# A change to a kernel

A Trainium2 kernel in Tile. Each change is traced through the code before it is run; then its result is given, and at the end why.

## The inputs

From the reference program:

~~~python
D_MODEL = 2048
BATCH = 1
SEQ = 256
DEPTH = 1
CHUNK = 64
HEAD_DIM = 128
MIX_WIDTH = D_MODEL
N_HEADS_FOX = MIX_WIDTH // (2 * HEAD_DIM)
N_HEADS_SB = MIX_WIDTH // (2 * HEAD_DIM)
WIDTH_FOX = N_HEADS_FOX * HEAD_DIM
WIDTH_SB = N_HEADS_SB * HEAD_DIM
IN_COLS = 3 * WIDTH_FOX + N_HEADS_FOX + 3 * WIDTH_SB
D_FF = ((8 * D_MODEL // 3 + 255) // 256) * 256
CONV_WIDTH = 3
Q_BLOCK = 128
EPS = 1e-6
kernel_name = "fox_stickbreak_hybrid_convffn"
_drawn_inputs = setup_inputs
def setup_inputs(seed: int = 0) -> dict:
    key = jax.random.key(seed)
    ks = jax.random.split(key, 14)
    nrm = jax.random.normal
    f32 = jnp.float32
    return {
        "x": nrm(ks[0], (BATCH, SEQ, D_MODEL), f32),
        "attn_norm": 1.0 + 0.02 * nrm(ks[1], (DEPTH, D_MODEL), f32),
        "w_in": nrm(ks[2], (DEPTH, D_MODEL, IN_COLS), f32) * D_MODEL ** -0.5,
        "b_forget": 3.0 + 0.5 * nrm(ks[3], (DEPTH, N_HEADS_FOX), f32),
        "q_norm": 1.0 + 0.02 * nrm(ks[4], (DEPTH, HEAD_DIM), f32),
        "k_norm": 1.0 + 0.02 * nrm(ks[5], (DEPTH, HEAD_DIM), f32),
        "out_norm_fox": 1.0 + 0.02 * nrm(ks[6], (DEPTH, WIDTH_FOX), f32),
        "out_norm_sb": 1.0 + 0.02 * nrm(ks[7], (DEPTH, WIDTH_SB), f32),
        "w_out": nrm(ks[8], (DEPTH, MIX_WIDTH, D_MODEL), f32) * MIX_WIDTH ** -0.5,
        "ffn_norm": 1.0 + 0.02 * nrm(ks[9], (DEPTH, D_MODEL), f32),
        "w_up": nrm(ks[10], (DEPTH, D_MODEL, 2 * D_FF), f32) * D_MODEL ** -0.5,
        "conv_w": nrm(ks[11], (DEPTH, CONV_WIDTH, 2 * D_FF), f32) * CONV_WIDTH ** -0.5,
        "conv_b": 0.02 * nrm(ks[12], (DEPTH, 2 * D_FF), f32),
        "w_down": nrm(ks[13], (DEPTH, D_FF, D_MODEL), f32) * D_FF ** -0.5,
    }
def setup_inputs(seed=0):
    import zlib
    import numpy as np
    out = dict(_drawn_inputs(seed))
    spreads = {}
    factors = {'q_norm': 6.291,
     'k_norm': 5.396,
     'out_norm_fox': 5.074,
     'out_norm_sb': 5.313,
     'ffn_norm': 4.844,
     'conv_b': 5.169}
    for name, (base, spread) in spreads.items():
        noise = np.random.default_rng([zlib.crc32(name.encode()), seed]).standard_normal(out[name].shape)
        drawn = base * np.exp(spread * noise) if base else spread * noise
        out[name] = __import__('jax').numpy.asarray(drawn.astype(out[name].dtype))
    for name, factor in factors.items():
        out[name] = (out[name] * factor).astype(out[name].dtype)
    return out
~~~

## The kernel

This version passes the check below.

~~~python
from collections import deque
from contextlib import ExitStack, nullcontext
import concourse.bass as bass
import concourse.tile as tile
from concourse import mybir
from concourse._compat import with_exitstack
F32 = mybir.dt.float32
F32R = mybir.dt.float32r
AF = mybir.ActivationFunctionType
ALU = mybir.AluOpType
AX = mybir.AxisListType
P = 128
D = 2048
S = 256
NT = S // P
KT = D // P
HD = 128
NH = 8
WF = NH * HD
IN_COLS = 6 * WF + NH
DFF = 5632
NFT = DFF // P
EPS = 1e-6
BIG = -1.0e30
QSCALE = HD ** -0.5
C_ID, C_TRI, C_ONE = (P * i for i in range(3))
C_MF = 3 * P
C_MS, C_NTRI, C_NONE = (C_MF + P * i for i in range(1, 4))
C_COLS = C_MF + 4 * P
AHEAD = 200
WINDOW = 2
FFN_PARTS = [(max(f, 0), f + 8) for f in range(-4, NFT - 4, 8)]
@with_exitstack
def hybrid_layer(
    ctx: ExitStack,
    tc: tile.TileContext,
    x: bass.AP,
    attn_norm: bass.AP,
    w_in: bass.AP,
    b_forget: bass.AP,
    q_norm: bass.AP,
    k_norm: bass.AP,
    out_norm_fox: bass.AP,
    out_norm_sb: bass.AP,
    w_out: bass.AP,
    ffn_norm: bass.AP,
    w_up: bass.AP,
    conv_w: bass.AP,
    conv_b: bass.AP,
    w_down: bass.AP,
    cst: bass.AP,
    out: bass.AP,
):
    nc = tc.nc
    act, dve = nc.scalar, nc.vector
    xf = x.rearrange("b s d -> (b s) d")
    of = out.rearrange("b s d -> (b s) d")
    wi, wo, wu, wd = w_in[0], w_out[0], w_up[0], w_down[0]
    const = ctx.enter_context(tc.tile_pool(name="const", bufs=1))
    big = ctx.enter_context(tc.tile_pool(name="big", bufs=1))
    small = ctx.enter_context(tc.tile_pool(name="small", bufs=4))
    psa = ctx.enter_context(tc.tile_pool(name="psa", bufs=2, space=bass.MemoryType.PSUM))
    psb = ctx.enter_context(tc.tile_pool(name="psb", bufs=2, space=bass.MemoryType.PSUM))
    def f32(t):
        return t.bitcast(F32)
    NC2 = 2 * NFT
    cs = const.tile([P, C_MF], F32, name="cs")
    prow = const.tile([50, P], F32, name="prow")
    bf = const.tile([P, NH], F32, name="bf")
    x2 = big.tile([P, NT, D], F32, name="x2", tag="x2")
    xt = [x2[:, t, :] for t in range(NT)]
    xp = xf.rearrange("(t p) d -> p t d", p=P)
    def load_x(k, n):
        nc.sync.dma_start(x2[:, :, k * P : (k + n) * P], xp[:, :, k * P : (k + n) * P])
    ident = cs[:, C_ID : C_ID + P]
    tri = cs[:, C_TRI : C_TRI + P]
    ones = cs[:, C_ONE : C_ONE + P]
    def load_parameters(masks):
        r0 = KT
        for src, n in (
            (ffn_norm, KT), (out_norm_fox, NH), (out_norm_sb, NH), (q_norm, 1), (k_norm, 1)
        ):
            nc.sync.dma_start(prow[r0 : r0 + n, :], src[0].rearrange("(n p) -> n p", p=P))
            r0 += n
        nc.sync.dma_start(cs[:, P:], cst[:, P:C_MF])
        nc.sync.dma_start(masks, cst[:, C_MF:])
        nc.sync.dma_start(bf, b_forget.to_broadcast([P, NH]))
    def rsqrt(out_, ss, scale, n):
        a = small.tile([P, n], F32, name="rs_a", tag=f"rs_a{n}")
        y = small.tile([P, n], F32, name="rs_y", tag=f"rs_y{n}")
        u = small.tile([P, n], F32, name="rs_u", tag=f"rs_u{n}")
        dve.tensor_scalar(a, ss, scale, EPS, op0=ALU.mult, op1=ALU.add)
        act.activation(y, a, AF.Ln)
        act.activation(y, y, AF.Exp, scale=-0.5)
        dve.tensor_tensor(u, a, y, op=ALU.mult)
        dve.tensor_tensor(u, u, y, op=ALU.mult)
        dve.tensor_scalar(u, u, -0.5, 1.5, op0=ALU.mult, op1=ALU.add)
        dve.tensor_tensor(out_, y, u, op=ALU.mult)
    pcol = const.tile([P, 50], F32, name="pcol")
    ga = const.tile([P, KT], F32, name="ga")
    g_ffn = pcol[:, KT : 2 * KT]
    g_fox, g_sb = pcol[:, 2 * KT : 2 * KT + NH], pcol[:, 2 * KT + NH : 2 * KT + 2 * NH]
    g_q, g_k = pcol[:, 48:49], pcol[:, 49:50]
    def columns(dst, rows, n):
        pp = psb.tile([P, 512], F32, name="pp", tag="t")
        nc.tensor.transpose(pp[:, :n], rows, ident[:n, :n])
        dve.tensor_copy(dst, pp[:, :n])
    hT = big.tile([P, KT, 2, S], F32R, name="hT")
    def transposed_split(k, g, n=2):
        ps = psb.tile([P, 2, S], F32, name="ps_x", tag="t")
        for j in range(n):
            for t in range(NT):
                nc.tensor.transpose(
                    ps[:, j, t * P : (t + 1) * P], xt[t][:, (k + j) * P : (k + j + 1) * P], ident
                )
        for j in range(n):
            i = k + j
            act.activation(hT[:, i, 0, :], ps[:, j, :], AF.Identity, scale=g[:, i : i + 1])
        for j in range(n):
            i = k + j
            dve.scalar_tensor_tensor(
                hT[:, i, 1, :], ps[:, j, :], g[:, i : i + 1], f32(hT[:, i, 0, :]),
                op0=ALU.mult, op1=ALU.subtract,
            )
    def sums_of_squares(ss, c, tiles=range(NT)):
        for t in tiles:
            junk = late.tile([P, 512], F32, name="junk", tag="raw", bufs=4)
            act.activation(junk, xt[t][:, c * 512 : (c + 1) * 512], AF.Square, accum_out=ss[:, t, c : c + 1])
    def token_factors(ss, n, diagonal=True):
        rstd = const.tile([P, NT], F32, name=f"rstd{n}")
        ssum = small.tile([P, NT], F32, name="ssum", tag="ssum")
        dve.tensor_reduce(ssum, ss, axis=AX.X, op=ALU.add)
        rsqrt(rstd, ssum, 1.0 / D, NT)
        dg = []
        for t in range(NT if diagonal else 0):
            dg.append(small.tile([P, P], F32, name="dg", tag="dg", bufs=2))
            dve.tensor_scalar(dg[t], ident, rstd[:, t : t + 1], None, op0=ALU.mult)
        return rstd, dg
    def in_every_partition(dg, n, pool):
        R = pool.tile([P, S], F32, name=f"R{n}")
        pr = psb.tile([P, S], F32, name="pr", tag="t")
        for t in range(NT):
            nc.tensor.matmul(pr[:, t * P : (t + 1) * P], ones, dg[t], start=t == 0, stop=t == NT - 1)
        dve.tensor_copy(R, pr)
        return R
    waiting = deque()
    def step():
        for g in list(waiting)[:WINDOW]:
            if next(g, g) is g:
                waiting.remove(g)
    def finish():
        while waiting:
            step()
    def load(src):
        raw = wraw.tile([P, 2048], F32, name="w_raw", tag="w_raw")
        a, b = src.shape[1:]
        nc.sync.dma_start(raw[:, : a * b].rearrange("p (a b) -> p a b", a=a), src)
        return raw
    def split(raw, a, b):
        hi = whi.tile([P, 2048], F32R, name="w_hi", tag="w_hi")
        lo = wlo.tile([P, 2048], F32R, name="w_lo", tag="w_lo")
        n = a * b
        act.copy(hi[:, :n], raw[:, :n])
        dve.tensor_tensor(lo[:, :n], raw[:, :n], f32(hi[:, :n]), op=ALU.subtract)
        return (
            hi[:, :n].rearrange("p (a b) -> p a b", a=a),
            lo[:, :n].rearrange("p (a b) -> p a b", a=a),
        )
    def weights(src, a, b):
        with tc.high_priority(offset=AHEAD):
            return split(load(src), a, b)
    def rows_of(w, k0, n, c0, cols):
        return w[k0 * P : (k0 + n) * P, c0 : c0 + cols].rearrange("(k p) c -> p k c", p=P)
    def in_three(accs, parts, n, lhs, starts, stops, more=False):
        hi, lo = parts
        order = [(i, l, hi) for i in range(n) for l in range(2)] + [(i, 0, lo) for i in range(n)]
        for j, (i, l, r) in enumerate(order):
            for t, o in enumerate(accs):
                nc.tensor.matmul(
                    o, lhs(i, l, t), r[:, i, :], start=starts and j == 0,
                    stop=stops and j == 3 * n - 1, skip_group_check=more,
                )
    def of_half(h, part, t):
        return h[:, part, t * P : (t + 1) * P]
    def token_major(lhs, w, k0, nk, c0, cols):
        acc = psa.tile([P, NT, 512], F32, name="acc", tag="acc")
        for k in range(0, nk, 4):
            parts = weights(rows_of(w, k0 + k, 4, c0, cols), 4, cols)
            in_three(
                [acc[:, t, :cols] for t in range(NT)], parts, 4,
                lambda i, part, t: of_half(lhs(k + i), part, t), k == 0, k + 4 == nk,
            )
            step()
        return acc
    def from_features(acc, parts, kh, n=8):
        hi, lo = parts
        for i0 in range(0, 8, n):
            for i in range(i0, i0 + n):
                k = 8 * kh + i
                for j in range(2):
                    nc.tensor.matmul(
                        acc[:, j, :], hi[:, i, j * P : (j + 1) * P],
                        hT[:, k].rearrange("p a b -> p (a b)"), start=k == 0, stop=False,
                    )
            for i in range(i0, i0 + n):
                k = 8 * kh + i
                for j in range(2):
                    nc.tensor.matmul(
                        acc[:, j, S:], lo[:, i, j * P : (j + 1) * P], hT[:, k, 0, :],
                        start=False, stop=k == KT - 1,
                    )
    def feature_major(w, c0, pool, tag):
        acc = pool.tile([P, 2, 512], F32, name="pu", tag=tag)
        for kh in range(2):
            from_features(acc, weights(rows_of(w, 8 * kh, 8, c0, 2 * P), 8, 2 * P), kh)
            step()
        return acc
    def summed(pool, acc, tag, **kw):
        t2 = pool.tile([P, 2, S], F32, name="t2", tag=tag, **kw)
        with tc.high_priority(offset=2 * AHEAD):
            act.copy(t2, acc[:, :, S:])
            dve.tensor_tensor(t2, acc[:, :, :S], t2, op=ALU.add)
        return t2
    with ExitStack() as actx:
        at = actx.enter_context(tc.tile_pool(name="at", bufs=1))
        pss = actx.enter_context(tc.tile_pool(name="pss", bufs=2, space=bass.MemoryType.PSUM))
        tmp = actx.enter_context(tc.tile_pool(name="tmp", bufs=2))
        wraw = actx.enter_context(tc.tile_pool(name="wraw", bufs=3))
        whi = actx.enter_context(tc.tile_pool(name="whi", bufs=2))
        wlo = actx.enter_context(tc.tile_pool(name="wlo", bufs=2))
        late = actx.enter_context(tc.tile_pool(name="late", bufs=1))
        def project(c0, cols):
            return token_major(lambda k: hT[:, k], wi, 0, KT, c0, cols)
        def scaled(dst, ps, t):
            act.activation(dst, ps, AF.Identity, scale=rstd1[:, t : t + 1])
        def to_heads(dst, rows, t, scale):
            ps = psb.tile([P, 4, P], F32, name="ps_h", tag="t")
            for h in range(4):
                nc.tensor.transpose(ps[:, h, :], rows[:, h * HD : (h + 1) * HD], ident)
            full, hi, lo = dst[t]
            for o in (full, hi):
                if o is not None:
                    act.activation(o, ps, AF.Identity, scale=scale)
            if lo is not None:
                dve.scalar_tensor_tensor(lo, ps, scale, f32(hi), op0=ALU.mult, op1=ALU.subtract)
        def fox_rows(acc, dst, g, steps=2):
            rows = []
            for t in range(NT):
                raw = late.tile([P, 512], F32, name="raw", tag="raw", bufs=4)
                scaled(raw, acc[:, t, :], t)
                rows.append(raw)
            for t in range(NT):
                raw = rows[t]
                r3 = raw.rearrange("p (h d) -> p h d", h=4)
                sq = late.tile([P, 512], F32, name="sq", tag="raw", bufs=4)
                dve.tensor_tensor(sq, raw, raw, op=ALU.mult)
                ss = small.tile([P, 4], F32, name="ss", tag="ss")
                dve.tensor_reduce(ss, sq.rearrange("p (h d) -> p h d", h=4), axis=AX.X, op=ALU.add)
                r = small.tile([P, 4], F32, name="r", tag="r")
                rsqrt(r, ss, 1.0 / HD, 4)
                dve.tensor_tensor(r3, r3, r.unsqueeze(2).to_broadcast([P, 4, HD]), op=ALU.mult)
            for _ in range(steps):
                yield
            for t in range(NT):
                to_heads(dst, rows[t], t, g)
                yield
        oT = [late.tile([P, 2, S], F32R, name=f"oT{h}") for h in range(NH)]
        vA_low = late.tile([P, WF], F32R, name="vA_low", tag="two_heads")
        done = []
        ssq = [late.tile([P, S], F32, name=f"ssq{i}") for i in range(2)]
        def attended(po, h, g, group):
            if len(done) == NH:
                two = late.tile([P, 2, 2, S], F32R, name="oT89", tag="two_heads")
                oT.extend([two[:, 0], two[:, 1]])
                oT.extend(late.tile([P, 2, S], F32R, name=f"oT{i}") for i in range(NH + 2, 2 * NH - 4))
                oT.extend(hT[:, KT - 4 + i] for i in range(4))
            done.append(group * NH + h)
            assert done[-1] == len(done) - 1
            o = oT[group * NH + h]
            act.activation(o[:, 0, :], po, AF.Identity, scale=g[:, h : h + 1])
            dve.scalar_tensor_tensor(
                o[:, 1, :], po, g[:, h : h + 1], f32(o[:, 0, :]), op0=ALU.mult, op1=ALU.subtract
            )
            if h == 0:
                act.activation(ssq[group], po, AF.Square)
            else:
                sq = tmp.tile([P, S], F32, name="osq", tag="t1", bufs=3)
                act.activation(sq, po, AF.Square)
                dve.tensor_tensor(ssq[group], ssq[group], sq, op=ALU.add)
        zeros = at.tile([P, S], mybir.dt.bfloat16, name="zeros")
        dve.memset(zeros, 0.0)
        nc.gpsimd.memset(ident, 0.0)
        nc.gpsimd.affine_select(
            ident, ident, pattern=[[-1, P]], base=0, channel_multiplier=1,
            compare_op=ALU.not_equal, fill=1.0,
        )
        idle = pss.tile([P, S], F32, name="idle", tag="s")
        def keep_busy(n):
            for _ in range(n):
                nc.tensor.matmul(idle, zeros[:, :P], zeros, start=True, stop=True)
        ss1 = const.tile([P, NT, 4], F32, name="ss1")
        def opening():
            acc = psa.tile([P, NT, 512], F32, name="acc", tag="acc")
            pairs = [[(0, 1), (1, 1)]] + [[(0, 2)]] * 7
            raws, parts = [], []
            def load_w(c, which=None, queue=nc.sync):
                if c == len(raws):
                    raw = wraw.tile([P, 2048], F32, name="w_raw", tag="w_raw")
                    raws.extend([raw[:, :1024], raw[:, 1024:]])
                for i, n in [(which, 1)] if which is not None else [(0, 2)]:
                    queue.dma_start(
                        raws[c][:, i * 512 : (i + n) * 512].rearrange("p (a b) -> p a b", a=n),
                        rows_of(wi, 2 * c + i, n, 0, 512),
                    )
            def split_w(c):
                hi = whi.tile([P, 2048], F32R, name="w_hi", tag="w_hi")
                lo = wlo.tile([P, 2048], F32R, name="w_lo", tag="w_lo")
                parts.append([t[:, :1024].rearrange("p (a b) -> p a b", a=2) for t in (hi, lo)])
                for i, n in pairs[c]:
                    cols = slice(i * 512, (i + n) * 512)
                    if c == i == 0:
                        dve.tensor_copy(hi[:, cols], raws[c][:, cols])
                        for k in range(2):
                            transposed_split(k, ga, 1)
                    else:
                        act.copy(hi[:, cols], raws[c][:, cols])
                    dve.tensor_tensor(
                        lo[:, cols], raws[c][:, cols], f32(hi[:, cols]), op=ALU.subtract
                    )
            def multiply(c, i, n, high):
                hi, lo = (p[:, i : i + n] for p in parts[c])
                order = [(j, l, hi) for j in range(n) for l in range(2)] if high else [(j, 0, lo) for j in range(n)]
                for m, (j, l, r) in enumerate(order):
                    for t in range(NT):
                        nc.tensor.matmul(
                            acc[:, t, :], of_half(hT[:, 2 * c + i + j], l, t), r[:, j, :],
                            start=high and c == i == m == 0, stop=not high and c == 7 and m == n - 1,
                        )
            load_x(0, 2)
            nc.scalar.dma_start(prow[:KT, :], attn_norm[0].rearrange("(n p) -> n p", p=P))
            act.preload_act_table_set("natural_log_exp_and_others")
            load_w(0, 0)
            load_w(0, 1, nc.scalar)
            load_x(2, 2)
            load_w(1, 0, nc.scalar)
            load_w(1, 1)
            load_x(4, 4)
            load_w(2)
            load_x(8, 4)
            load_w(3)
            load_x(12, 4)
            load_w(4)
            load_w(5)
            keep_busy(12)
            columns(ga, prow[:KT, :], KT)
            split_w(0)
            keep_busy(4)
            def behind(c):
                transposed_split(2 * c + 2, ga)
                split_w(c + 1)
            multiply(0, 0, 1, True)
            multiply(0, 1, 1, True)
            behind(0)
            sums_of_squares(ss1, 0, [0])
            multiply(0, 0, 1, False)
            multiply(0, 1, 1, False)
            for c in range(1, 8):
                if c < 7:
                    behind(c)
                sums_of_squares(ss1, c // 2, [c % 2])
                if c == 2:
                    load_w(6)
                    load_w(7)
                multiply(c, 0, 2, True)
                multiply(c, 0, 2, False)
            return acc
        with tc.high_priority(offset=AHEAD), tc.manual_schedule(
            engines={mybir.EngineType.PE, mybir.EngineType.DVE, mybir.EngineType.Activation, mybir.EngineType.SP}
        ):
            acc_q0 = opening()
        masks = late.tile([P, 4 * P], F32, name="masks", tag="raw", bufs=4)
        load_parameters(masks)
        rstd1, _ = token_factors(ss1, 1, diagonal=False)
        columns(pcol, prow, 50)
        masksR = at.tile([P, 4 * P], F32R, name="masksR")
        dve.tensor_copy(masksR, masks)
        ntri = masksR[:, 2 * P :]
        mask2, limit2 = (
            f32(masksR[:, i * P : (i + 1) * P]).unsqueeze(1).to_broadcast([P, 2, P]) for i in range(2)
        )
        limit = f32(masksR[:, P : 2 * P])
        gq = const.tile([P, 1], F32, name="gq")
        dve.tensor_scalar(gq, g_q, QSCALE, None, op0=ALU.mult)
        low = big.tile([P, 2, 16 * P], F32R, name="low", tag="x2")
        scored = []
        def of_four(t):
            return t.rearrange("p (h s) -> p h s", h=4)
        def full_tile(name):
            return at.tile([P, 4, P], F32, name=name, tag="full", bufs=4)
        def high_tile(name):
            return at.tile([P, 4, S], F32R, name=name, tag="high", bufs=2)
        def fox_queries(half):
            hi, lo = (of_four(low[:, half, 4 * P * i : 4 * P * (i + 1)]) for i in range(2))
            return (full_tile(f"qA{half}"), None, None), (None, hi, lo)
        def fox_keys(half):
            hi, lo = high_tile(f"kA{half}"), of_four(low[:, half, 8 * P :])
            return (full_tile(f"kA{half}_0"), hi[:, :, :P], lo[:, :, :P]), (None, hi[:, :, P:], lo[:, :, P:]), (hi, lo)
        def of_parts(o, a, b, start, stop):
            for i, (j, k) in enumerate(((0, 0), (0, 1), (1, 0))):
                nc.tensor.matmul(o, a[j], b[k], start=start and i == 0, stop=stop and i == 2)
        qT0 = fox_queries(0)
        waiting.append(fox_rows(acc_q0, qT0, gq, 4))
        step()
        vA = (at.tile([P, WF], F32R, name="vA"), vA_low, at.tile([P, WF], F32, name="vA_t1"))
        def values(dst, acc):
            hi, lo, rest = dst
            scaled(hi, acc[:, 0, :], 0)
            scaled(rest, acc[:, 1, :], 1)
            dve.scalar_tensor_tensor(
                lo, acc[:, 0, :], rstd1[:, 0:1], f32(hi), op0=ALU.mult, op1=ALU.subtract
            )
        lf = at.tile([P, NT, NH], F32, name="lf")
        for j in range(3):
            acc = project(2 * WF + 344 * j, 344)
            n = 344 if j < 2 else 336
            for t in range(NT):
                if j == 2:
                    dve.scalar_tensor_tensor(
                        lf[:, t, :], acc[:, t, 336:344], rstd1[:, t : t + 1], bf,
                        op0=ALU.mult, op1=ALU.add,
                    )
            values([v[:, 344 * j : 344 * j + n] for v in vA], acc[:, :, :n])
        c_of = at.tile([P, NT, NH], F32, name="c_of")
        minus_c = [at.tile([P, 4, S], F32, name=f"minus_c{i}", tag=f"minus_c{i}") for i in range(2)]
        dram = actx.enter_context(tc.tile_pool(name="dram", bufs=1, space=bass.MemoryType.DRAM))
        c_rows = dram.tile([NH, S], F32, name="c_rows")
        def gates():
            la = tmp.tile([P, NT, NH], F32, name="la", tag="la")
            act.activation(la, lf, AF.Abs)
            act.activation(la, la, AF.Exp, scale=-1.0)
            act.activation(la, la, AF.Ln, bias=1.0)
            dve.scalar_tensor_tensor(lf, lf, 0.0, la, op0=ALU.min, op1=ALU.subtract)
            yield
            pc = psb.tile([P, NT, NH], F32, name="pc", tag="t")
            nc.tensor.matmul(pc[:, 0, :], tri, lf[:, 0, :], start=True, stop=False)
            nc.tensor.matmul(pc[:, 1, :], ones, lf[:, 0, :], start=False, stop=False)
            nc.tensor.matmul(pc[:, 1, :], tri, lf[:, 1, :], start=False, stop=True)
            dve.tensor_copy(c_of, pc)
            yield
            pr = psb.tile([P, S], F32, name="pcr", tag="t")
            for t in range(NT):
                nc.tensor.transpose(pr[:NH, t * P : (t + 1) * P], c_of[:, t, :], ident)
            mine = tmp.tile([P, S], F32, name="mine", tag="t1", bufs=3)
            act.activation(mine[:NH], pr[:NH], AF.Identity, scale=-1.0)
            nc.gpsimd.dma_start(c_rows, mine[:NH])
            for i in range(2):
                rows = c_rows[4 * i : 4 * i + 4, :]
                nc.gpsimd.dma_start(minus_c[i], rows.unsqueeze(0).to_broadcast([P, 4, S]))
        waiting.append(gates())
        step()
        def weighted(v, hs, w):
            wp, w1 = w
            po = psb.tile([P, S], F32, name="ps_o", tag="t")
            for i, (j, k) in enumerate(((0, 0), (0, 1), (1, 0))):
                nc.tensor.matmul(po, v[j][:, hs], wp[:, k], start=i == 0, stop=False)
            nc.tensor.matmul(po[:, P:], v[2][:, hs], w1, start=False, stop=True)
            return po
        def weights_tiles(name):
            return (
                tmp.tile([P, 2, S], F32R, name=name, tag="pT"),
                tmp.tile([P, P], F32, name=f"{name}1", tag="pT1"),
            )
        def fox_head(h, qT, kT, first):
            while any(g in waiting for g in first):
                yield
            yield
            ps = pss.tile([P, 3, P], F32, name="ps_s", tag="s")
            s0, s1 = ps[:, 0, :], ps[:, 1:3, :].rearrange("p a b -> p (a b)")
            j = h % 4
            nc.tensor.matmul(s0, qT[0][0][:, j, :], kT[0][0][:, j, :], start=True, stop=False)
            of_parts(s1, [t[:, j, :] for t in qT[1][1:]], [t[:, j, :] for t in kT[2]], False, True)
            scored.append(h)
            pr = tmp.tile([P, 3, P], F32, name="pr", tag="pr")
            p0, p1 = pr[:, 0, :], pr[:, 1:3, :].rearrange("p a b -> p (a b)")
            for o, s, t in ((p0, s0, 0), (p1, s1, 1)):
                dve.scalar_tensor_tensor(
                    o, minus_c[h // 4][:, h % 4, : (t + 1) * P], c_of[:, t, h : h + 1], s, op0=ALU.add, op1=ALU.add
                )
            diagonal = pr[:, 0::2, :]
            dve.tensor_tensor(diagonal, diagonal, mask2, op=ALU.add)
            nm = small.tile([P, NT], F32, name="nm", tag="nm")
            dve.tensor_reduce(nm[:, 0:1], p0, axis=AX.X, op=ALU.max, negate=True)
            dve.tensor_reduce(nm[:, 1:2], p1, axis=AX.X, op=ALU.max, negate=True)
            l = small.tile([P, NT], F32, name="l", tag="l")
            act.activation(p0, p0, AF.Exp, bias=nm[:, 0:1], accum_out=l[:, 0:1])
            act.activation(p1, p1, AF.Exp, bias=nm[:, 1:2], accum_out=l[:, 1:2])
            rl = small.tile([P, NT], F32, name="rl", tag="rl")
            dve.reciprocal(rl, l)
            dve.tensor_scalar(p0, p0, rl[:, 0:1], None, op0=ALU.mult)
            dve.tensor_scalar(p1, p1, rl[:, 1:2], None, op0=ALU.mult)
            yield
            yield
            pt = pss.tile([P, 3, P], F32, name="ps_p", tag="s")
            for i in range(3):
                nc.tensor.transpose(pt[:, i, :], pr[:, i, :], ident)
            pT, pT1 = weights_tiles("pT")
            pt0 = pt[:, 0:2, :].rearrange("p a b -> p (a b)")
            act.copy(pT[:, 0], pt0)
            act.copy(pT1, pt[:, 2, :])
            dve.tensor_tensor(pT[:, 1], pt0, f32(pT[:, 0]), op=ALU.subtract)
            yield
            attended(weighted(vA, slice(h * HD, (h + 1) * HD), (pT, pT1)), h, g_fox, 0)
        for half in range(2):
            if half:
                qT = fox_queries(1)
                waiting.append(fox_rows(project(512, 512), qT, gq))
                step()
            else:
                qT = qT0
            kT = fox_keys(half)
            waiting.append(fox_rows(project(WF + 512 * half, 512), kT, g_k))
            step()
            first = list(waiting)
            for h in range(4 * half, 4 * half + 4):
                waiting.append(fox_head(h, qT, kT, first))
        B0 = 3 * WF + NH
        R1 = at.tile([P, S], F32, name="R1")
        row1 = dram.tile([NT, P], F32, name="row1")
        for t in range(NT):
            nc.gpsimd.dma_start(row1[t : t + 1, :].rearrange("t p -> p t"), rstd1[:, t : t + 1])
        nc.gpsimd.dma_start(R1, row1.rearrange("t p -> (t p)").unsqueeze(0).to_broadcast([P, S]))
        def sb_heads(c0, scale, parts):
            heads = []
            for i in range(0, 4, 2):
                acc = feature_major(wi, c0 + i * P, psa, "acc")
                t2 = summed(tmp, acc, "t2", bufs=1)
                dve.scalar_tensor_tensor(
                    t2, t2, scale, R1.unsqueeze(1).to_broadcast([P, 2, S]), op0=ALU.mult, op1=ALU.mult
                )
                full, hi, lo = parts(i)
                some = t2[:, :, : hi.shape[2]]
                act.copy(hi, some)
                act.copy(full, t2[:, :, P:])
                dve.tensor_tensor(lo, some, f32(hi), op=ALU.subtract)
                heads.extend((full[:, j, :], hi[:, j, :], lo[:, j, :]) for j in range(2))
            return heads
        def last_rows(name, n):
            return [late.tile([P, 4 * P], F32R, name=name, tag="raw", bufs=4) for _ in range(n)]
        def sb_queries(half):
            places = []
            def parts(i):
                if not places:
                    assert scored[:4] == [0, 1, 2, 3]
                    lows = last_rows("q1_low", 2) if half else [low[:, 0, 4 * P * j : 4 * P * (j + 1)] for j in range(2)]
                    places.extend((full_tile(f"qB{half}_1"), high_tile(f"qB{half}"), lows))
                full, hi, lows = places
                return full[:, i : i + 2, :], hi[:, i : i + 2, :], lows[i // 2].rearrange("p (h s) -> p h s", h=2)
            return sb_heads(B0 + 512 * half, QSCALE, parts)
        def sb_keys(half):
            places = []
            def parts(i):
                if not places:
                    two = last_rows("k1_parts", 2) if half else [low[:, 0, 4 * P * j : 4 * P * (j + 1)] for j in (2, 3)]
                    places.extend((full_tile(f"kB{half}_1"), *(of_four(t) for t in two)))
                return tuple(o[:, i : i + 2, :] for o in places)
            return sb_heads(B0 + WF + 512 * half, 1.0, parts)
        def sb_head(h, qT, kT, v):
            (q1, *q), (k1, *k) = qT[h % 4], kT[h % 4]
            ps = pss.tile([P, 3, P], F32, name="ps_z", tag="s")
            z0, z1 = ps[:, 0:2, :].rearrange("p a b -> p (a b)"), ps[:, 2, :]
            zz = ps.rearrange("p a b -> p (a b)")
            mm = nc.tensor.matmul
            of_parts(z0, k, q, True, False)
            mm(z1, k1, q1, start=False, stop=True)
            scored.append(NH + h)
            e = tmp.tile([P, 3 * P], F32, name="e", tag="pr")
            act.activation(e, zz, AF.Abs)
            act.activation(e, e, AF.Exp, scale=-1.0)
            act.activation(e, e, AF.Ln, bias=1.0)
            sp = tmp.tile([P, 3, P], F32, name="sp", tag="sp", bufs=1)
            diagonal = sp[:, 0::2, :]
            sp = sp.rearrange("p a b -> p (a b)")
            dve.scalar_tensor_tensor(sp, zz, 0.0, e, op0=ALU.max, op1=ALU.add)
            dve.tensor_tensor(diagonal, diagonal, limit2, op=ALU.min)
            sps = tmp.tile([P, 2, 3 * P], F32R, name="sps", tag="sps")
            act.copy(sps[:, 0, :], sp)
            dve.tensor_tensor(sps[:, 1, :], sp, f32(sps[:, 0, :]), op=ALU.subtract)
            yield
            for i in range(2):
                s = sps[:, i, :]
                mm(zz, ntri[:, :P], s, start=False, stop=False, skip_group_check=True)
                mm(ps[:, 1, :], ntri[:, P:], s[:, 2 * P :], start=False, stop=i == 1, skip_group_check=True)
            e = tmp.tile([P, 3, P], F32, name="e", tag="pr")
            act.activation(e, ps, AF.Exp)
            w, w1 = weights_tiles("w")
            dve.tensor_tensor(e[:, 0, :], e[:, 0, :], limit, op=ALU.min)
            e0 = e[:, 0:2, :].rearrange("p a b -> p (a b)")
            act.copy(w[:, 0], e0)
            dve.tensor_tensor(w1, e[:, 2, :], limit, op=ALU.min)
            dve.tensor_tensor(w[:, 1], e0, f32(w[:, 0]), op=ALU.subtract)
            yield
            attended(weighted(v, slice((h % 4) * HD, (h % 4 + 1) * HD), (w, w1)), h, g_sb, 1)
        for half in range(2):
            qT = sb_queries(half)
            kT = sb_keys(half)
            acc = project(B0 + 2 * WF + 512 * half, 512)
            assert scored[:4] == [0, 1, 2, 3]
            v = [
                at.tile([P, 512], dt, name=f"{name}{half}", tag=tag, bufs=1)
                for name, dt, tag in (("vB", F32R, "vB"), ("vBlo", F32R, "minus_c0"), ("vBt1", F32, "vBt1"))
            ]
            values(v, acc)
            for h in range(4 * half, 4 * half + 4):
                waiting.append(sb_head(h, qT, kT, v))
        ss2 = const.tile([P, NT, 4], F32, name="ss2")
        def next_rows(c):
            for k in range(4 * c, 4 * c + 4, 2):
                transposed_split(k, g_ffn)
            yield
        for group in range(2):
            rg = const.tile([P, NT], F32, name=f"rg{group}")
            if group == 1:
                finish()
            for c in range(4):
                acc = token_major(lambda k: oT[group * NH + k], wo, group * NH, NH, 512 * c, 512)
                if group == c == 0:
                    assert scored[: NH + 4] == list(range(NH + 4))
                    x2 = big.tile([P, NT, D], F32, name="x2", tag="x2")
                    xt[:] = [x2[:, t, :] for t in range(NT)]
                    for t in range(NT):
                        nc.gpsimd.dma_start(xt[t], xf[t * P : (t + 1) * P, :])
                if c == 0:
                    pg = psb.tile([P, NT], F32, name="pg", tag="t")
                    for t in range(NT):
                        nc.tensor.matmul(
                            pg[:, t : t + 1], ssq[group][:, t * P : (t + 1) * P], ones[:, 0:1],
                            start=t == 0, stop=t == NT - 1,
                        )
                    rsqrt(rg, pg, 1.0 / WF, NT)
                for t in range(NT):
                    xs = xt[t][:, c * 512 : (c + 1) * 512]
                    dve.scalar_tensor_tensor(
                        xs, acc[:, t, :], rg[:, t : t + 1], xs, op0=ALU.mult, op1=ALU.add
                    )
                if group == 1:
                    sums_of_squares(ss2, c)
                    waiting.append(next_rows(c))
    rstd2, dg2 = token_factors(ss2, 2)
    ccol = const.tile([P, 4, NC2], F32, name="ccol")
    wlo = ctx.enter_context(tc.tile_pool(name="wlo2", bufs=3))
    whi = ctx.enter_context(tc.tile_pool(name="whi2", bufs=3))
    wraw = ctx.enter_context(tc.tile_pool(name="wraw2", bufs=4))
    wsum = ctx.enter_context(tc.tile_pool(name="wsum", bufs=1))
    ff = ctx.enter_context(tc.tile_pool(name="ff", bufs=2))
    fu = ctx.enter_context(tc.tile_pool(name="fu", bufs=1))
    psf = ctx.enter_context(tc.tile_pool(name="psf", bufs=2, space=bass.MemoryType.PSUM))
    crow = ff.tile([NC2, 4, P], F32, name="crow", tag="val", bufs=1)
    nc.sync.dma_start(crow[:, :3, :], conv_w[0].rearrange("w (n p) -> n w p", p=P))
    nc.sync.dma_start(crow[:, 3, :], conv_b[0].rearrange("(n p) -> n p", p=P))
    up = [fu.tile([P, 2, 2 + S], F32, name=f"up{i}") for i in range(2)]
    for u in up:
        dve.memset(u[:, :, 0:2], 0.0)
    tokens = []
    def parameters():
        pc = psb.tile([P, 4, NC2], F32, name="pcc", tag="t")
        for i in range(4):
            nc.tensor.transpose(pc[:, i, :], crow[:, i, :], ident[:NC2, :NC2])
        dve.tensor_copy(ccol, pc)
    steps = []
    def new_step(load, sums, prepare, matmuls, follow=None):
        steps.append((load, sums, prepare, matmuls, follow))
    class Part:
        def __init__(self, f_lo, f_hi):
            self.f_lo, self.f_hi = f_lo, f_hi
            self.pairs, self.gates, self.sums = [], [], []
    def convolved(ps, f0, tag, bufs):
        u = up[f0 // 2 % 2 ^ (f0 >= NFT)]
        yield
        t2 = ff.tile([P, 2, S], F32, name="t2", tag="t2")
        act.copy(t2, ps[:, :, S:])
        dve.tensor_tensor(t2, ps[:, :, :S], t2, op=ALU.add)
        R = tokens[0].unsqueeze(1).to_broadcast([P, 2, S])
        dve.tensor_tensor(u[:, :, 2:], t2, R, op=ALU.mult)
        yield
        yield
        a = ff.tile([P, 2, S], F32, name=tag, tag=tag, bufs=bufs)
        taps = [ff.tile([P, 2, S], F32, name="tap", tag="t2") for _ in range(2)]
        for j in range(2):
            f = f0 + j
            act.activation(
                a[:, j, :], u[:, j, 2:], AF.Identity,
                scale=ccol[:, 2, f : f + 1], bias=ccol[:, 3, f : f + 1],
            )
        for w in range(2):
            for j in range(2):
                f = f0 + j
                act.activation(
                    taps[w][:, j, :], u[:, j, w : w + S], AF.Copy, scale=ccol[:, w, f : f + 1]
                )
        yield
        for tap in taps:
            dve.tensor_tensor(a, a, tap, op=ALU.add)
        return a
    def gate_follows(part, ps, f0):
        a = yield from convolved(ps, f0, "gate", 4)
        yield
        act.activation(a, a, AF.Silu)
        part.gates.append(a)
    T5, S2, S4, T7 = (0, 1), (1, 1), (1, 0), (0, 0)
    def val_follows(part, ps, f0):
        a = yield from convolved(ps, NFT + f0, "val", 1)
        gate = part.gates[(f0 - part.f_lo) // 2]
        dve.tensor_tensor(gate, gate, a, op=ALU.mult)
        yield
        g2 = ff.tile([P, 2, 2, S], F32R, name="g2", tag="g2", bufs=7)
        act.copy(g2[:, 0], gate)
        yield
        dve.tensor_tensor(g2[:, 1], gate, f32(g2[:, 0]), op=ALU.subtract)
        part.pairs.append(g2)
        if part.f_hi == NFT:
            return
        half = (part.f_hi - part.f_lo) // 4
        n = len(part.pairs) - 1 - half
        if n >= 0:
            g1, g2 = part.gates[n], part.gates[n + half]
            a11, a21 = g1[:, :, :P], g1[:, :, P:]
            a12, a22 = g2[:, :, :P], g2[:, :, P:]
            dve.tensor_tensor(a11, a11, a21, op=ALU.subtract)
            dve.tensor_tensor(a21, a21, a22, op=ALU.subtract)
            dve.scalar_tensor_tensor(a22, a11, -1.0, a22, op0=ALU.mult, op1=ALU.subtract)
            dve.tensor_tensor(a12, a12, a22, op=ALU.add)
        if n == half - 1:
            both = [(part.gates[n], part.gates[n + half]) for n in range(half)]
            yield
            for gs in both:
                s = ff.tile([P, 2, 2, 2, S], F32R, name="s", tag="s")
                for i, g in enumerate(gs):
                    act.copy(s[:, 0, i], g)
                part.sums.append(s)
            yield
            for s, gs in zip(part.sums, both):
                for i, g in enumerate(gs):
                    dve.tensor_tensor(s[:, 1, i], g, f32(s[:, 0, i]), op=ALU.subtract)
    def up_pieces(part, f0, follows):
        c0 = f0 * P + (DFF if follows is val_follows else 0)
        cell = []
        def piece(kh):
            mem = {}
            def loads():
                mem["raw"] = load(rows_of(wu, 8 * kh, 8, c0, 2 * P))
            def prepare():
                mem["parts"] = split(mem["raw"], 8, 2 * P)
            def matmuls():
                if kh == 0:
                    cell.append(psa.tile([P, 2, 512], F32, name="pu", tag="acc"))
                from_features(cell[0], mem["parts"], kh, 8 if c0 else 4)
            new_step(loads, None, prepare, matmuls, (lambda: follows(part, cell[0], f0)) if kh else None)
        piece(0)
        yield
        piece(1)
        yield
    def added(c, ps, t, op=ALU.add, final=False, n=512):
        xs = xt[t][:, c : c + n]
        dve.tensor_tensor(xs, xs, ps, op=op)
        if final:
            nc.sync.dma_start(of[t * P : (t + 1) * P, c : c + n], xs)
        yield
    def down_in_seven(part, c0):
        nk = (part.f_hi - part.f_lo) // 2
        w11, w12, w21, w22 = (
            rows_of(wd, part.f_lo + nk * h, nk, c0 + i * 512, 512) for h in range(2) for i in range(2)
        )
        mem = {}
        def of_pairs(h, t):
            return lambda i, p, _: part.pairs[(nk * h + i) // 2][:, p, i % 2, t * P : (t + 1) * P]
        def of_sums(q):
            n, t = q
            return lambda i, p, _: part.sums[i // 2][:, p, n, i % 2, t * P : (t + 1) * P]
        def plus(into, src):
            nc.gpsimd.dma_start(
                mem[into][:, : nk * 512].rearrange("p (a b) -> p a b", a=nk), src, accum_op=ALU.add
            )
        def product(bank, new, lhs, weights, to, op=ALU.add, load_=None, sums=None, then=None):
            t, h = to
            def loads():
                for name, src in load_ or ():
                    mem[name] = load(src)
            def prepare():
                mem["parts", bank, to] = split(mem[weights], nk, 512)
                if then:
                    then()
            def matmuls():
                if new:
                    pool, tag = (psf, "a") if bank == "bank_a" else (psb, "t")
                    mem[bank] = pool.tile([P, 512], F32, name=bank, tag=tag)
                in_three([mem[bank]], mem["parts", bank, to], nk, lhs(), new, True, more=not new)
            new_step(
                loads, sums, prepare, matmuls,
                lambda: added(c0 + 512 * h, mem[bank], t, op),
            )
        def sum_of(a, b, into, then=None):
            def sums():
                if into not in mem:
                    mem[into] = wsum.tile([P, 2048], F32, name="w_sum", tag="w_sum")
                w, x, y = (mem[m][:, : nk * 512] for m in (into, a, b))
                dve.tensor_tensor(w, x, y, op=ALU.add)
                if then:
                    then()
            return sums
        product("bank_a", True, lambda: of_pairs(0, 0), "11", (0, 0), load_=[("11", w11)])
        yield
        product("bank_c", True, lambda: of_pairs(1, 0), "21", (0, 0), load_=[("21", w21)])
        yield
        product("bank_b", True, lambda: of_sums(T5), "w", (1, 1), load_=[("12", w12)], sums=sum_of("11", "12", "w", lambda: plus("12", w22)))
        yield
        product("bank_a", False, lambda: of_sums(S2), "w", (0, 1), ALU.subtract, [("22", w22)], sum_of("w", "22", "w"), lambda: plus("w", w21))
        yield
        product("bank_a", False, lambda: of_sums(T7), "12", (1, 1), ALU.subtract)
        yield
        product("bank_b", False, lambda: of_sums(S4), "22", (0, 1))
        yield
        product("bank_a", False, lambda: of_pairs(1, 1), "w", (1, 0))
        yield
    def down_plain(part, c):
        n = (part.f_hi - part.f_lo) // 4
        ends = c == D - 512
        sizes = [(0, 0, 512), (1, 0, 256), (1, 256, 256)] if ends else [(t, 0, 512) for t in range(NT)]
        cells = []
        def piece(kh):
            mem = {}
            def loads():
                mem["raw"] = load(rows_of(wd, part.f_lo + 4 * kh, 4, c, 512))
            def prepare():
                mem["parts"] = split(mem["raw"], 4, 512)
            def product(some):
                hi, lo = mem["parts"]
                order = [(i, l, hi) for i in range(4) for l in range(2)] + [(i, 0, lo) for i in range(4)]
                for j, (i, l, r) in enumerate(order):
                    g = part.pairs[2 * kh + i // 2][:, :, i % 2]
                    for (t, c0, cols), o in some:
                        nc.tensor.matmul(
                            o, of_half(g, l, t), r[:, i, c0 : c0 + cols],
                            start=kh == 0 and j == 0, stop=kh == n - 1 and j == 11,
                        )
            def matmuls():
                if kh == 0 and ends:
                    for i, (_, _, cols) in enumerate(sizes):
                        pool, tag = (psf, "a") if i < 2 else (psb, "t")
                        cells.append(pool.tile([P, 512], F32, name="bank_a", tag=tag)[:, :cols])
                elif kh == 0:
                    acc = psa.tile([P, NT, 512], F32, name="acc", tag="acc")
                    cells.extend(acc[:, t, :] for t in range(NT))
                both = list(zip(sizes, cells))
                for some in [[b] for b in both] if ends and kh == n - 1 else [both]:
                    product(some)
            def follow():
                for (t, c0, cols), o in zip(sizes, cells):
                    yield from added(c + c0, o, t, final=True, n=cols)
            new_step(loads, None, prepare, matmuls, follow if kh == n - 1 else None)
        for kh in range(n):
            piece(kh)
            yield
    last = None
    for f_lo, f_hi in FFN_PARTS:
        part = Part(f_lo, f_hi)
        pieces = [
            p for f in range(f_lo, f_hi, 2) for follows in (gate_follows, val_follows)
            for p in [up_pieces(part, f, follows)] * 2
        ]
        behind = deque(g for c in (0, 1024) for g in [down_in_seven(last, c)] * 7 if last)
        for i, piece in enumerate(pieces):
            next(piece)
            if i >= 16 - 14 and behind:
                next(behind.popleft())
        last = part
    for c in (0, 1024):
        halves = [down_plain(last, c + i * 512) for i in range(2)]
        for g in halves + halves:
            next(g)
    ctx.enter_context(
        tc.manual_schedule(
            engines={mybir.EngineType.PE, mybir.EngineType.DVE, mybir.EngineType.Activation, mybir.EngineType.SP}
        )
    )
    LOAD, SUM, SPLIT = 6, 4, 2
    following = []
    def follow():
        following[:] = [g for g in following if next(g, g) is not g]
    for n in range(-LOAD, len(steps) + 8):
        def at(ahead, what):
            if 0 <= n + ahead < len(steps) and steps[n + ahead][what]:
                return steps[n + ahead][what]()
        with tc.high_priority(offset=2 * AHEAD) if n < 0 else nullcontext():
            at(LOAD, 0)
            follow()
            at(SPLIT, 2)
            follow()
            at(SUM, 1)
            at(0, 3)
            if n >= 0:
                step()
            if n == 1:
                tokens.append(in_every_partition(dg2, 2, const))
            if n == 2:
                parameters()
            follows = at(0, 4)
            if follows:
                following.append(follows)
def _constants():
    import numpy as np
    c = np.zeros((P, C_COLS), np.float32)
    i, j = np.arange(P)[:, None], np.arange(P)[None, :]
    c[:, C_ID : C_ID + P] = i == j
    c[:, C_TRI : C_TRI + P] = i <= j
    c[:, C_ONE : C_ONE + P] = 1.0
    c[:, C_NTRI : C_NTRI + P] = np.where(i >= j, -1.0, 0.0)
    c[:, C_NONE : C_NONE + P] = -1.0
    c[:, C_MF : C_MF + P] = np.where(j > i, BIG, 0.0)
    c[:, C_MS : C_MS + P] = np.where(i >= j, 0.0, -BIG)
    return c
_INS = [
    "x", "attn_norm", "w_in", "b_forget", "q_norm", "k_norm", "out_norm_fox", "out_norm_sb",
    "w_out", "ffn_norm", "w_up", "conv_w", "conv_b", "w_down",
]
_OUTS = [((1, S, D), "float32")]
def kernel(**inputs):
    import numpy as _np
    import concourse.bacc as _bacc
    import concourse.tile as _tile
    from concourse import mybir as _mybir
    from concourse.bass_utils import run_bass_kernel_spmd as _run
    nc = _bacc.Bacc("TRN2", target_bir_lowering=False, num_devices=1)
    given = {name: _np.ascontiguousarray(inputs[name]) for name in _INS}
    given["cst"] = _constants()
    arrays, args = {}, []
    for name, a in given.items():
        arrays[f"in_{name}_dram"] = a
        args.append(nc.dram_tensor(f"in_{name}_dram", a.shape, _mybir.dt.from_np(a.dtype), kind="ExternalInput").ap())
    for i, (shape, dtype) in enumerate(_OUTS):
        dt = _mybir.dt.from_np(_np.dtype(dtype))
        args.append(nc.dram_tensor(f"out_{i}_dram", shape, dt, kind="ExternalOutput").ap())
    with _tile.TileContext(nc) as tc:
        hybrid_layer(tc, *args)
    r = _run(nc, [arrays], core_ids=[0])
    got = tuple(r.results[0][f"out_{i}_dram"] for i in range(len(_OUTS)))
    return got[0]
~~~

## The check

Each version is built for the chip and then run in the instruction-level simulator with its race detector on. The run must end, and the outputs must be finite and agree with the reference within bounds. A version can fail by a data race, a semaphore race, a deadlock, NaN or inf, wrong values, a read of memory that it has not written, or a refusal by the build. The simulator fills memory that was never written with NaN and refuses most reads of bytes that still belong to an earlier tile. Tile gives a tile its slot at its first write; tiles of one tag take their slots in the order in which the code first writes them, while other ready work may be reordered; a deadlock over slots is found when the kernel is built.

## Change 1, to the kernel above

~~~diff
--- before.py
+++ after.py
@@ -717,8 +717,6 @@
         yield
         dve.tensor_tensor(g2[:, 1], gate, f32(g2[:, 0]), op=ALU.subtract)
         part.pairs.append(g2)
-        if part.f_hi == NFT:
-            return
         half = (part.f_hi - part.f_lo) // 4
         n = len(part.pairs) - 1 - half
         if n >= 0:
@@ -765,7 +763,7 @@
         if final:
             nc.sync.dma_start(of[t * P : (t + 1) * P, c : c + n], xs)
         yield
-    def down_in_seven(part, c0):
+    def down_in_seven(part, c0, final=False):
         nk = (part.f_hi - part.f_lo) // 2
         w11, w12, w21, w22 = (
             rows_of(wd, part.f_lo + nk * h, nk, c0 + i * 512, 512) for h in range(2) for i in range(2)
@@ -780,7 +778,7 @@
             nc.gpsimd.dma_start(
                 mem[into][:, : nk * 512].rearrange("p (a b) -> p a b", a=nk), src, accum_op=ALU.add
             )
-        def product(bank, new, lhs, weights, to, op=ALU.add, load_=None, sums=None, then=None):
+        def product(bank, new, lhs, weights, to, op=ALU.add, load_=None, sums=None, then=None, ends=False):
             t, h = to
             def loads():
                 for name, src in load_ or ():
@@ -796,7 +794,7 @@
                 in_three([mem[bank]], mem["parts", bank, to], nk, lhs(), new, True, more=not new)
             new_step(
                 loads, sums, prepare, matmuls,
-                lambda: added(c0 + 512 * h, mem[bank], t, op),
+                lambda: added(c0 + 512 * h, mem[bank], t, op, final and ends),
             )
         def sum_of(a, b, into, then=None):
             def sums():
@@ -809,17 +807,17 @@
             return sums
         product("bank_a", True, lambda: of_pairs(0, 0), "11", (0, 0), load_=[("11", w11)])
         yield
-        product("bank_c", True, lambda: of_pairs(1, 0), "21", (0, 0), load_=[("21", w21)])
+        product("bank_c", True, lambda: of_pairs(1, 0), "21", (0, 0), load_=[("21", w21)], ends=True)
         yield
         product("bank_b", True, lambda: of_sums(T5), "w", (1, 1), load_=[("12", w12)], sums=sum_of("11", "12", "w", lambda: plus("12", w22)))
         yield
         product("bank_a", False, lambda: of_sums(S2), "w", (0, 1), ALU.subtract, [("22", w22)], sum_of("w", "22", "w"), lambda: plus("w", w21))
         yield
-        product("bank_a", False, lambda: of_sums(T7), "12", (1, 1), ALU.subtract)
-        yield
-        product("bank_b", False, lambda: of_sums(S4), "22", (0, 1))
-        yield
-        product("bank_a", False, lambda: of_pairs(1, 1), "w", (1, 0))
+        product("bank_a", False, lambda: of_sums(T7), "12", (1, 1), ALU.subtract, ends=True)
+        yield
+        product("bank_b", False, lambda: of_sums(S4), "22", (0, 1), ends=True)
+        yield
+        product("bank_a", False, lambda: of_pairs(1, 1), "w", (1, 0), ends=True)
         yield
     def down_plain(part, c):
         n = (part.f_hi - part.f_lo) // 4
@@ -873,10 +871,10 @@
             if i >= 16 - 14 and behind:
                 next(behind.popleft())
         last = part
-    for c in (0, 1024):
-        halves = [down_plain(last, c + i * 512) for i in range(2)]
-        for g in halves + halves:
-            next(g)
+    seven = down_in_seven(last, 0, final=True)
+    halves = [down_plain(last, 1024 + i * 512) for i in range(2)]
+    for g in "01sssss0ss1":
+        next(seven if g == "s" else halves[int(g)])
     ctx.enter_context(
         tc.manual_schedule(
             engines={mybir.EngineType.PE, mybir.EngineType.DVE, mybir.EngineType.Activation, mybir.EngineType.SP}
~~~

### Trace

**Step 1. The diff, hunk by hunk.**
- `val_follows`: the early return for `part.f_hi == NFT` goes. The last part now also rewrites its four `gate` tiles and writes two `s` tiles (tag "s", bufs 2).
- `down_in_seven` gains `final`, and `product` gains `ends`. `added` gets `final and ends`, which issues output DMAs on `nc.sync`.
- `ends=True` is set on products 2, 5, 6 and 7.
- The tail replaces four `down_plain` generators with one `down_in_seven(last, 0, final=True)` and two `down_plain` at 1024 and 1536, interleaved by `"01sssss0ss1"`. It touches psf "a" (2), psb "t" (2), psa "acc" (2), `w_raw` (4), `w_sum` (1) and the hi/lo pools (3 each).

**Step 2. Coverage and generator counts.**
`FFN_PARTS` is (0,4), (4,12), (12,20), (20,28), (28,36), (36,44). The last part has `f_hi == 44 == NFT`, so `nk = 4` and `n = 8 // 4 = 2` pieces per plain half. The string has seven "s", two "0" and two "1", which matches seven yields and two yields each. Columns 0..1023 come from the seven products, 1024..1535 from `halves[0]` and 1536..2047 from `halves[1]`. Nothing is missed or doubled.

**Step 3. Which products finish a block?**
Block (0,0) is added by products 1 and 2; (1,1) by 3 and 5; (0,1) by 4 and 6; (1,0) by 7. The `ends` flags stand on 2, 5, 6 and 7, so each block is stored once, after its last addition. Earlier parts' additions belong to earlier steps, and the `dma_start` reads the `xs` that the preceding `tensor_tensor` writes, a dependency Tile tracks.

**Step 4. Are `pairs` and `sums` there in time?**
Let U be the step of the last up piece (i = 15, `val_follows` for f0 = 42). One `behind` step follows at U+1. The tail is then:
- U+2 `halves[0]` piece 0; U+3 `halves[1]` piece 0
- U+4 to U+8 products 1 to 5
- U+9 `halves[0]` piece 1
- U+10, U+11 products 6 and 7
- U+12 `halves[1]` piece 1

The follow generator starts after step U and gets two advances per iteration, both before `at(0, 3)`. Advances 1 to 4 run through `convolved`, 5 multiplies the gate, 6 copies `g2[:, 0]`, 7 writes `g2[:, 1]` and appends the pair, 8 writes the high halves and appends to `part.sums`, and 9 writes the low halves. Advance 7 is the first of iteration U+4, and 9 is the first of U+5. Product 2 at U+5 reads `pairs[2]` and `pairs[3]`; product 3 at U+6 reads `sums`. Each is recorded before its reader.

**Step 5. Do the gate rewrites damage the pairs?**
For the last part `half = 2`. At the third pair n = 0 and gates 0 and 2 are rewritten; at the fourth n = 1 and gates 1 and 3. Each `g2` was already taken from its gate: `dve.tensor_tensor(g2[:, 1], gate, ...)` precedes the rewrite. `down_plain` reads only `part.pairs`. The two `s` slots were last read by the previous part's product 6 near U-1, before advance 8. This closes.

**Step 6. The weight buffers.**
Loads run six steps ahead and splits two ahead. The raw tiles in order are h0p0, h1p0, "11", "21", "12", "22", h0p1, h1p1. The load for h0p1 at U+3 needs a fifth-from-last tile: "11" is split at U+2 and summed with "12" by `sum_of("11", "12", "w", ...)` also at U+2. The load for h1p1 at U+6 follows the split of "21" at U+3. `w_sum` is first written again at U+2, and the previous use was split at U-1. No circle is found here.

**Step 7. PSUM psf, tag "a", two slots.**
`halves[1]` is `down_plain(last, 1024 + 512)`, and `ends = c == D - 512` is 1536 == 1536, so it is true. At U+3 `kh == 0 and ends` runs `pool, tag = (psf, "a") if i < 2 else (psb, "t")` for three cells: two psf tiles and one psb tile. Does piece 0 write all of them? The list is `[[b] for b in both] if ends and kh == n - 1 else [both]`; with kh = 0 and n = 2 it is `[both]`, and `product(some)` writes all three. Both psf slots are therefore taken at U+3, once the earlier `bank_a` is released.

These cells are accumulated again at U+12 (`start=kh == 0 and j == 0`, `stop=kh == n - 1 and j == 11`), and read only by `follow` after U+12. Neither slot can be released before that.

At U+4 product 1 has `bank == "bank_a"` and `new` true, so it does `pool, tag = (psf, "a")` and `mem[bank] = pool.tile(...)`. `in_three` then writes this third live tile of a two-slot tag.

**Step 8. Can anything free a slot, or can the order change?**
Product 1's first matmul waits for the release of a `halves[1]` cell. That release depends on the U+12 matmuls and the DVE adds after them. Both products' matmuls are on PE, and `tc.manual_schedule` names `EngineType.PE` for this whole loop, so the U+12 matmuls stand behind the waiting one. A piece of PE work cannot be pulled forward past it. The wait points at itself: `bank_a` at U+4 needs U+12, and U+12 needs U+4 to have issued.

Is another bank available? psa holds 2 tiles of `[P, 2, 512]` F32, 4 KiB or two banks each, so four banks; psb has two and psf two. That is all eight 2 KiB banks in the Trainium skill's PSUM page, and a tag only draws on its own slots in any case.

**Step 9. Did the old order avoid this?**
It was h0p0, h1p0, h0p1, h1p1 for each c. With c = 1024 the final `halves[1]` took both psf slots with no `bank_a` to be created afterwards; the earlier ones were finished. The old tail therefore held at most two psf tiles. The new one asks for three.

**Step 10. The remaining tags.**
psb "t": the third cell of `halves[1]` holds one slot from U+3 to after U+12. `bank_c` at U+5 takes the other, and its add is recorded at the first `follow()` of U+6, before `bank_b` is created there. That would go through with one slot. psa "acc": only `halves[0]` holds one. Neither adds a second fault.

**Step 11. Weighing.**
The arithmetic, flags, column cover and timing of `sums` hold up. The slot circle on psf "a" is independent of timing and is met when slots are assigned, before any value exists. The forecast is a deadlock over PSUM slots, found at the build.

Verdict before the run: it deadlocks (chance of passing: 3 in 100).

### Result

The version deadlocked.

~~~text
DeadlockException: Deadlock detected!
Tile bank_a_9232 (needed by I-9233, InstMatmult from kernel.py::179) is waiting for a slot of tag 'a' of pool 'psf' (bufs=2); all of that tag's slots are held by bank_a_9178, bank_a_9179.
Tile w_hi_9250 (needed by I-9252, InstTensorCopy from kernel.py::163) is waiting for a slot of tag 'w_hi' (without tag= or offset=, a tile's tag is its name) of pool 'whi2' (bufs=3); all of that tag's slots are held by w_hi_9125, w_hi_9171, w_hi_9222.
If the tiles on a line above must be live at the same time, raise bufs= for their tag or give some of them another tag.
  line 940, in kernel: with _tile.TileContext(nc) as tc:
~~~

## Trying a fix

Steps 7 and 8 found it: `bank_a_9232` is product 1's bank, `bank_a_9178` and `bank_a_9179` are the two psf cells of `halves[1]`. `w_hi_9250` merely queues behind that matmul. A repair must start `halves[1]` after product 7; the order string decides this.

~~~diff
--- before.py
+++ after.py
@@ -874,5 +874,5 @@
     seven = down_in_seven(last, 0, final=True)
     halves = [down_plain(last, 1024 + i * 512) for i in range(2)]
-    for g in "01sssss0ss1":
+    for g in "0sss0ssss11":
         next(seven if g == "s" else halves[int(g)])
     ctx.enter_context(
~~~

Product 7's add is now recorded before `halves[1]` takes both psf slots. A hidden fault closes too: adjacent products 3 and 4 put the second sum into `w` (U+3) before product 3's split (U+4). With a plain piece between, split and sum share U+3, split first. Products 2 and 3 move to U+4 and U+5, just after pairs and low sums are recorded. Raw tiles recount to four; the tighter timing remains the main risk. Chance of passing: 90 in 100.

The patched version passed the check.

The run confirms that the string `"0sss0ssss11"` builds and agrees with the reference; it does not test the two orderings apart, nor was it on a chip. The patch cures the fault. It gives up the overlap of `halves[1]` with the products. "A repair must start `halves[1]` after product 7" is too strong: `psa` has a second slot, so one cell drawn from it in `down_plain` would also relieve `psf`, though that alone would leave products 3 and 4 adjacent.

## Why change 1 failed

The deciding rule is in the code and the message: a tag serves at most `bufs` live tiles, and a wait whose release stands later in the same fixed engine order never ends. Before the change the tail ran `down_plain` alone, so no `bank_a` of `down_in_seven` was wanted while its cells lived.

A second fault lay behind it, by the code and not by a run: Tile keeps program order on `w`, so a sum traced before a split changes what the split reads. Sums run four steps ahead and splits two, so product 4 has to stand at least two steps after product 3. In the loop over `FFN_PARTS` an up piece between two products gave that distance; in `"01sssss0ss1"` they were adjacent.

On a chip. The build stops while the instructions are being ordered, so no program exists and nothing reaches a chip.

The trace in hindsight. The forecast of a deadlock was right. Step 7 decided it by counting `psf`, and step 8 closed the circle through the fixed PE order; both hold. Step 6 counted `w_raw` and the slot of `w_sum`, but neither the three `w_hi` slots, which here only follow from the blocked PE queue, nor the order of the writes and reads inside `w_sum`. There the second sum, traced at U+3, comes before product 3's split at U+4, so step 11's statement that the arithmetic holds up does not stand for that order. The build stopped before any value could show it. The patched version shows that the added flags, sums and column split hold up in its own order.

To carry over. When two generators that allocate from one tag, in PSUM or SBUF, are interleaved under a fixed engine order, list each tile's first write and last read along the new order and compare the peak with `bufs`. Count tiles held across another generator's steps by a piece that finishes late. Where stages run different numbers of steps ahead, check also that a buffer rewritten in place is read before its next rewrite.
